# A change to a kernel

A Trainium2 kernel in Tile. Each change is traced through the code before it is run; then its result is given, and at the end why.

## The inputs

From the reference program:

~~~python
D_MODEL = 2048
BATCH = 1
SEQ = 512
DEPTH = 1
N_MIXERS = 4
D_FF = 4 * D_MODEL
NORM_EPS = 1e-6
FNET_GROUPS = 8
FNET_GC = D_MODEL // FNET_GROUPS
CONV_WIDTH = 31
GRID_W = 64
NA_HEADS = 16
NA_HEAD_DIM = D_MODEL // NA_HEADS
NA_WIN_H = 8
NA_WIN_W = 16
NA_QCOLS = 16
NA_KBAND = 2 * NA_WIN_W
S5_GC = 16
S5_GROUPS = D_MODEL // S5_GC
S5_STATE = 64
kernel_name = "hybrid_fnet_conformer_natten_s5_encoder"
~~~

The reference program's inputs, by name, type and shape:

~~~text
x: float32 [1, 512, 2048]
mix_norm: float32 [1, 2048]
fnet_w: float32 [1, 2048, 2048]
fnet_b: float32 [1, 2048]
conv_w_in: float32 [0, 2048, 4096]
conv_b_in: float32 [0, 4096]
conv_w_dw: float32 [0, 31, 2048]
conv_b_dw: float32 [0, 2048]
conv_ln_g: float32 [0, 2048]
conv_ln_b: float32 [0, 2048]
conv_w_out: float32 [0, 2048, 2048]
conv_b_out: float32 [0, 2048]
na_w_qkv: float32 [0, 2048, 6144]
na_q_gain: float32 [0, 128]
na_k_gain: float32 [0, 128]
na_rpb: float32 [0, 16, 15, 31]
na_w_o: float32 [0, 2048, 2048]
s5_w_in: float32 [0, 2048, 2048]
s5_a_re: float32 [0, 2, 128, 64]
s5_a_im: float32 [0, 2, 128, 64]
s5_log_dt: float32 [0, 2, 128]
s5_b_re: float32 [0, 2, 128, 64, 16]
s5_b_im: float32 [0, 2, 128, 64, 16]
s5_c_re: float32 [0, 2, 128, 16, 64]
s5_c_im: float32 [0, 2, 128, 16, 64]
s5_d: float32 [0, 128, 16]
s5_w_glu: float32 [0, 2048, 4096]
mlp_norm: float32 [1, 2048]
mlp_w1: float32 [1, 2048, 8192]
mlp_w2: float32 [1, 8192, 2048]
~~~

## The kernel

This version passes the check below.

~~~python
from contextlib import ExitStack
import numpy as np
import concourse.bass as bass
import concourse.tile as tile
from concourse import mybir
from concourse._compat import with_exitstack
F32 = mybir.dt.float32
F32R = mybir.dt.float32r
AF = mybir.ActivationFunctionType
ALU = mybir.AluOpType
P = 128
S = 512
D = 2048
DFF = 8192
G = 8
GC = D // G
EPS = 1e-6
NP = 258
NQ = 256
NT = P + 2 + P
NF = D // P
NE = 8
ZR = 40
AHEAD = 2
WARM = 10
WL0_AFTER = 11
FOLDS = (4, 5, 6, 7)
LOWS = (9, 9)
START = "zxc"
ADDED = (0, 1, 2)
SUM_AT = 5
HIGH0 = (6, 7)
SPLIT_WX = 11
X_COLS = 3
X_SPLIT = 5
HIGH1 = 2
LOW1 = (3, 3)
RAW_V = (0, 2, 4)
ORDERED = (mybir.EngineType.PE, mybir.EngineType.Activation, mybir.EngineType.DVE, mybir.EngineType.Pool)
NU = 64
BLK = 7 * 256
T1, T3, B11, T4, T2, B21, B22, B12 = range(8)
PRODUCTS = (("P1", 0, 0, B11), ("P2", 0, 1, B21), ("P4", 0, 2, T4), ("P6", 1, 2, T2), ("P7", 1, 0, T3), ("P5", 1, 1, T1), ("P3", 1, 3, B22))
ORTHO = 1.0 / float(np.sqrt(S * GC))
_A = np.arange(128)
_B = np.r_[128, 255:128:-1]
_GROUPS = np.arange(G)[:, None] * GC
_COLS = (_GROUPS[:, :, None] + np.stack([_A, _B])[None]).ravel()
_HALF = np.arange(128)
_FIRST = np.r_[_HALF, 128, 256 - _HALF[1:]]
_ORDER = np.r_[_FIRST, S - _FIRST[1:], 256]
_C1 = [("cc", P + 1), ("ss", P - 1)]
_C2 = [("tab", 4 * NT), ("zq", 1), ("sx", 1)]
_C3 = [("ex", G * P)]
def _offsets(parts):
    off, at = {}, 0
    for name, n in parts:
        off[name] = at
        at += n
    return off, at
def _constants():
    c = np.arange(P)
    odd = (c % 2).astype(np.float64)
    cc = np.cos(2 * np.pi * ((c[:, None] * c[None, :]) % GC) / GC)
    cc[0] = 1 - odd
    cc[:, 0] = 1 - odd
    ss = np.sin(2 * np.pi * ((c[:, None] * c[None, :]) % GC) / GC)
    c1 = [cc, odd[:, None], ss[:, 1:]]
    kp = np.r_[_HALF, 128, 0]
    kq = np.r_[128, _HALF[1:]]
    tabs = []
    for t in range(4):
        n = _ORDER.reshape(2, P, 2)[t // 2, :, t % 2, None]
        tabs += [np.cos(2 * np.pi * ((n * kp) % S) / S) * ORTHO, np.sin(2 * np.pi * ((n * kq) % S) / S) * ORTHO]
    zq = np.ones((P, 1))
    zq[0] = 0.0
    sx = np.where((np.arange(P)[:, None] % 16) < G, 1.0, -1.0)
    c2 = [*tabs, zq, sx]
    ex = np.zeros((P, G, P))
    for g in range(G):
        ex[g, g] = odd
        ex[32 + g, g] = odd
    c3 = [ex.reshape(P, G * P)]
    return [np.concatenate(v, 1).astype(np.float32) for v in ([np.eye(P)], c1, c2, c3)]
@with_exitstack
def fnet_mlp_kernel(ctx: ExitStack, tc, xt, xz, g2t, bt, wl, wx, w1, w2, c0, c1, c2, c3, act_d, out):
    nc = tc.nc
    small = ctx.enter_context(tc.tile_pool(name="small", bufs=1))
    wraw = ctx.enter_context(tc.tile_pool(name="wraw", bufs=2))
    wspl = ctx.enter_context(tc.tile_pool(name="wspl", bufs=2))
    tmp = ctx.enter_context(tc.tile_pool(name="tmp", bufs=1))
    mix = ctx.enter_context(tc.tile_pool(name="mix", bufs=2))
    ps = ctx.enter_context(tc.tile_pool(name="ps", bufs=8, space=bass.MemoryType.PSUM))
    keep = ctx.enter_context(tc.tile_pool(name="keep", bufs=1))
    def f32(t):
        return t.bitcast(F32)
    def bank():
        return ps.tile([P, 512], F32, name="ps")
    def load_w(src):
        raw = wraw.tile([P, D], F32, name="raw", tag="raw")
        nc.sync.dma_start(out=raw, in_=src)
        return raw
    def w_tiles():
        hi = wspl.tile([P, D], F32R, name="w_hi", tag="w_hi")
        lo = wspl.tile([P, D], F32R, name="w_lo", tag="w_lo")
        return hi, lo
    def split_w(raw, hi=None, lo=None):
        if hi is None:
            hi, lo = w_tiles()
        nc.scalar.copy(out=hi, in_=raw)
        nc.vector.tensor_tensor(out=lo, in0=raw, in1=f32(hi), op=ALU.subtract)
        return hi, lo
    def mm3(out_ps, l_hi, l_lo, r_hi, r_lo, start, stop):
        nc.tensor.matmul(out_ps, l_hi, r_hi, start=start, stop=False)
        nc.tensor.matmul(out_ps, l_hi, r_lo, start=False, stop=False)
        nc.tensor.matmul(out_ps, l_lo, r_hi, start=False, stop=stop)
    def rsqrt(v, r, y, t):
        nc.scalar.activation(out=t, in_=v, func=AF.Sqrt)
        nc.vector.reciprocal(out=y, in_=t)
        nc.vector.tensor_tensor(out=t, in0=y, in1=y, op=ALU.mult)
        nc.vector.tensor_tensor(out=t, in0=t, in1=v, op=ALU.mult)
        nc.vector.tensor_scalar(out=t, in0=t, scalar1=-0.5, scalar2=1.5, op0=ALU.mult, op1=ALU.add)
        nc.vector.tensor_tensor(out=r, in0=y, in1=t, op=ALU.mult)
        return r
    def in_program_order(first):
        info = mybir.DependencyInfo(mybir.DependencyClass.NoSync, mybir.DependencyReason.DATA)
        ahead = {}
        for ins in nc.cur_bb.bb.instructions[first:]:
            if ins.engine in ORDERED:
                if ins.engine in ahead:
                    tc.add_manual_dep(ins, ahead[ins.engine], info, reason="program order")
                ahead[ins.engine] = ins.name
    start = len(nc.cur_bb.bb.instructions)
    warm = small.tile([P, 1], F32, name="warm")
    nc.vector.memset(warm, 1.0)
    nc.scalar.activation(out=warm, in_=warm, func=AF.Sqrt)
    all_ones = small.tile([P, P], F32, name="all_ones")
    nc.vector.memset(all_ones, 1.0)
    idle_ps = bank()
    for _ in range(WARM):
        nc.tensor.matmul(idle_ps[:, :P], all_ones, all_ones, start=True, stop=True)
    sums = tmp.tile([P, D], F32, name="sums")
    c0_sb = small.tile([P, P + NF], F32, name="c0_sb")
    g2_sb = small.tile([P, NF], F32, name="g2_sb")
    b_sb = small.tile([P, NF], F32, name="b_sb")
    blk_a = ctx.enter_context(tc.tile_pool(name="blk_a", bufs=3, side="right"))
    def columns(n):
        t = blk_a.tile([P, 3602], F32R, name="cols", tag="blk_a")
        at = 0
        def take(w):
            nonlocal at
            at += w
            return t[:, at - w:at]
        return take
    take = [columns(i) for i in range(3)]
    p_hi = [take[0](NP) for g in range(G)]
    p_lo = [take[1](NP) for g in range(G)]
    qs = [take[g // 5](NQ) for g in range(15)] + [take[2](NQ)]
    q_hi, q_lo = qs[:G], qs[G:]
    xs = take[0](NP)
    wxs = take[2](D)
    ph = tc.alloc_tile_pool(name="ph", bufs=1, side="right")
    ph2 = tc.alloc_tile_pool(name="ph2", bufs=2, side="right")
    o1, n1 = _offsets(_C1)
    o2, n2 = _offsets(_C2)
    o3, n3 = _offsets(_C3)
    ident, g1_sb = c0_sb[:, :P], c0_sb[:, P:]
    c1_sb = ph.tile([P, n1], F32, name="c1_sb")
    c2_sb = ph.tile([P, n2], F32, name="c2_sb")
    ex_r = ph.tile([P, G * P], F32R, name="ex_r")
    x3 = [keep.tile([P, 3, S], F32, name="x3", tag="x3", bufs=5) for _ in range(5)]
    x1 = [x3[f // 3][:, f % 3] for f in range(NF - 1)] + [keep.tile([P, S], F32, name="x15", tag="x15")]
    xz_sb = ph.tile([P, 2 * S + 2], F32, name="xz_sb")
    z8 = ph.tile([P, S], F32R, name="z8")
    wx_raw = ph.tile([P, 256], F32, name="wx_raw")
    wx_hi = ph.tile([P, 256], F32R, name="wx_hi")
    wx_lo = ph.tile([P, 256], F32R, name="wx_lo")
    early_raw = []
    nc.sync.dma_start(out=c0_sb, in_=c0)
    nc.scalar.dma_start(out=x1[1], in_=xt[P:2 * P, :])
    for what in START:
        if what == "x":
            nc.sync.dma_start(out=x1[0], in_=xt[0:P, :])
        elif what == "z":
            nc.scalar.dma_start(out=xz_sb[0:ZR], in_=xz)
        elif what == "c":
            nc.sync.dma_start(out=c1_sb, in_=c1)
    for f in range(2, NF):
        nc.sync.dma_start(out=x1[f], in_=xt[f * P:(f + 1) * P, :])
        if f == WL0_AFTER:
            early_raw.append(load_w(wl[0]))
    nc.vector.memset(f32(ex_r), 0.0)
    nc.vector.memset(f32(z8), 0.0)
    nc.gpsimd.memset(f32(wxs), 0.0)
    nc.gpsimd.dma_start(out=ex_r[0:ZR], in_=c3[0:ZR, o3["ex"]:o3["ex"] + G * P])
    for t in [*p_hi, *p_lo, xs]:
        nc.gpsimd.memset(f32(t)[:, 257:NP], 0.0)
    nc.sync.dma_start(out=c2_sb, in_=c2)
    nc.sync.dma_start(out=wx_raw, in_=wx.rearrange("r (b c) -> (r b) c", b=8))
    early_raw.append(load_w(wl[1]))
    ccx = c1_sb[:, o1["cc"]:o1["cc"] + P + 1]
    ssx = c1_sb[:, o1["ss"]:o1["ss"] + P - 1]
    tab = c2_sb[:, o2["tab"]:o2["tab"] + 4 * NT]
    zq = c2_sb[:, o2["zq"]:o2["zq"] + 1]
    sx = c2_sb[:, o2["sx"]:o2["sx"] + 1]
    def chunk(v, t):
        return v.rearrange("p (h k q) -> p h q k", h=2, q=2)[:, t // 2, t % 2]
    H = D // 2
    raw = ph.tile([P, G, 4, 256], F32, name="raw")
    ms = ph.tile([P, 4, G], F32, name="ms")
    ones = ph.tile([P, 2], F32, name="ones")
    nc.vector.memset(ones, 1.0)
    nc.vector.memset(ms, 0.0)
    quads = [wspl.tile([P, D], F32, name=f"sq{i}", tag=("w_hi", "w_lo")[i]) for i in range(2)]
    added = [quads[i // 4][:, i % 4 * S:(i % 4 + 1) * S] for i in range(8)]
    def add_squares(g):
        if g in ADDED:
            i = 2 * ADDED.index(g)
            for k in (0, 1):
                if i + k:
                    nc.vector.tensor_tensor(out=added[0], in0=added[0], in1=added[i + k], op=ALU.add)
    def square_sums():
        vp = bank()[:, :8]
        for t in range(4):
            nc.tensor.matmul(vp[:, 2 * t:2 * t + 2], chunk(added[0], t), ones, start=True, stop=True)
        nc.vector.tensor_copy(out=ms[:, :, ADDED[0]], in_=vp.rearrange("p (t k) -> p t k", k=2)[:, :, 0])
    def transposes(g):
        if g in ADDED:
            return None
        tp = [bank(), bank()]
        for i in range(2):
            for t in range(4):
                o = (t % 2) * 256 + i * P
                nc.tensor.transpose(out=tp[t // 2][:, o:o + P], in_=chunk(x1[2 * g + i], t), identity=ident)
        return tp
    def squares(g, tp):
        if g in ADDED:
            i = 2 * ADDED.index(g)
            for k in (0, 1):
                nc.scalar.activation(out=added[i + k], in_=x1[2 * g + k], func=AF.Square)
            return
        for t in range(4):
            v = tp[t // 2][:, t % 2 * 256:t % 2 * 256 + 256]
            nc.scalar.activation(out=v, in_=v, func=AF.Square, accum_out=ms[:, t, g:g + 1])
    def fold_channels(g):
        xa, xb = x1[2 * g], x1[2 * g + 1]
        s = ph2.tile([P, S], F32, name="s", tag="s")
        ee = ph2.tile([P, S], F32, name="ee")
        oo = ph2.tile([P, S], F32, name="oo")
        ga = g1_sb[:, 2 * g:2 * g + 1]
        nc.scalar.mul(out=s, in_=xb, mul=g1_sb[:, 2 * g + 1:2 * g + 2])
        nc.vector.scalar_tensor_tensor(out=oo, in0=xa, scalar=ga, in1=s, op0=ALU.mult, op1=ALU.subtract)
        zeros = zero_rows() if g == 0 else iter([])
        next(zeros, None)
        nc.vector.scalar_tensor_tensor(out=ee, in0=xa, scalar=ga, in1=s, op0=ALU.mult, op1=ALU.add)
        next(zeros, None)
        return ee, oo
    def zero_rows():
        z0, z1 = xz_sb[0:ZR, 0:S], xz_sb[0:ZR, S:2 * S]
        nc.scalar.mul(out=z1, in_=z1, mul=xz_sb[0:ZR, 2 * S + 1:2 * S + 2])
        nc.vector.scalar_tensor_tensor(
            out=z0, in0=z0, scalar=xz_sb[0:ZR, 2 * S:2 * S + 1], in1=z1, op0=ALU.mult, op1=ALU.subtract
        )
        yield
        nc.scalar.copy(out=z8[0:ZR], in_=z0)
        nc.vector.tensor_tensor(out=z8[32:ZR], in0=z0[32:ZR], in1=f32(z8)[32:ZR], op=ALU.subtract)
        yield
    def channel_dft(g, ee, oo):
        banks = [bank(), bank()]
        for t in range(4):
            o = (t % 2) * 256 + P + 1
            nc.tensor.matmul(banks[t // 2][:, o:o + P - 1], chunk(oo, t), ssx, start=True, stop=True)
        yield
        for t in range(4):
            o = (t % 2) * 256
            pb = banks[t // 2]
            nc.tensor.matmul(pb[:, o:o + P + 1], chunk(ee, t), ccx, start=True, stop=False)
            nc.tensor.matmul(pb[:, o:o + P], chunk(z8, t), ex_r[:, g * P:(g + 1) * P], start=False, stop=True)
        yield banks
    def keep_raw(g, banks):
        for h in range(2):
            copy = nc.vector.tensor_copy if h == 0 and g in RAW_V else nc.scalar.copy
            copy(out=raw[:, g, 2 * h:2 * h + 2], in_=banks[h].rearrange("p (t k) -> p t k", t=2))
    def split_wx():
        nc.scalar.copy(out=wx_hi, in_=wx_raw)
        nc.vector.tensor_tensor(out=wx_lo, in0=wx_raw, in1=f32(wx_hi), op=ALU.subtract)
        for o, part in ((0, wx_hi), (32, wx_hi), (64, wx_lo)):
            nc.gpsimd.dma_start(out=wxs[o:o + 2 * G].rearrange("r (b c) -> r b c", b=8), in_=part)
    def scale_tables():
        mv = ph.tile([P, 4], F32, name="mv")
        nc.vector.reduce_sum(out=mv, in_=ms, axis=mybir.AxisListType.X)
        nc.vector.tensor_scalar(out=mv, in0=mv, scalar1=1.0 / D, scalar2=EPS, op0=ALU.mult, op1=ALU.add)
        r1 = rsqrt(mv, *(ph.tile([P, 4], F32, name=f"{v}1") for v in ("r", "y", "t")))
        for t in (1, 0, 2, 3):
            ts = tab[:, t * NT:(t + 1) * NT]
            if t % 3:
                nc.vector.tensor_scalar(out=ts, in0=ts, scalar1=r1[:, t:t + 1], scalar2=None, op0=ALU.mult)
            else:
                nc.scalar.mul(out=ts, in_=ts, mul=r1[:, t:t + 1])
    def parity_products(lhs, lo, width):
        bk = bank()
        outs = bk[:, 0:width], bk[:, width:2 * width]
        for odd in (1, 0):
            for t in (odd, 3 - odd):
                nc.tensor.matmul(outs[odd], lhs(t), tab[:, t * NT + lo:t * NT + lo + width], start=t < 2, stop=t >= 2)
        return outs
    def cos_columns(even, odd, tag="ee"):
        full = ph2.tile([P, NP], F32, name="full", tag=tag)
        nc.vector.tensor_tensor(out=full[:, 0:P], in0=even[:, 0:P], in1=odd[:, 0:P], op=ALU.add)
        nc.vector.tensor_tensor(out=full[:, P + 1:256], in0=even[:, 1:P], in1=odd[:, 1:P], op=ALU.subtract)
        nc.vector.tensor_tensor(
            out=full[:, P:257:P], in0=even[:, P:P + 2], in1=odd[:, P:P + 2], op=ALU.subtract
        )
        return full[:, :257]
    def sin_columns(even, odd):
        full = ph2.tile([P, NP], F32, name="full", tag="oo")
        nc.vector.tensor_tensor(out=full[:, 0:P], in0=odd, in1=even, op=ALU.add)
        nc.vector.tensor_tensor(out=full[:, P:256], in0=odd, in1=even, op=ALU.subtract)
        return full[:, :256]
    def odd_columns(odd_ps):
        odd = ph2.tile([P, P + 2], F32, name="odd", tag="odd", bufs=4)[:, :odd_ps.shape[1]]
        nc.scalar.copy(out=odd, in_=odd_ps)
        return odd
    def position_dft(g):
        cp = parity_products(lambda t: raw[:, g, t, 0:P], 0, P + 2)
        sp = parity_products(lambda t: raw[:, g, t, P:], P + 2, P)
        return cp, sp
    def position_columns(cp, sp):
        c_odd, s_odd = odd_columns(cp[1]), odd_columns(sp[1])
        return cos_columns(cp[0], c_odd), sin_columns(sp[0], s_odd)
    def position_split(g, fp, fq):
        nc.scalar.copy(out=p_hi[g][:, :257], in_=fp)
        nc.scalar.mul(out=q_hi[g], in_=fq, mul=zq)
        nc.vector.tensor_tensor(out=p_lo[g][:, :257], in0=fp, in1=f32(p_hi[g])[:, :257], op=ALU.subtract)
        nc.vector.scalar_tensor_tensor(out=q_lo[g], in0=fq, scalar=zq, in1=f32(q_hi[g]), op0=ALU.mult, op1=ALU.subtract)
    def fold_parts(raw_w, n):
        fw = sums[:, n % 2 * H:(n % 2 + 1) * H]
        nc.vector.tensor_tensor(out=fw, in0=raw_w[:, :H], in1=raw_w[:, H:], op=ALU.add)
        yield
        nc.vector.tensor_tensor(out=raw_w[:, :H], in0=raw_w[:, :H], in1=raw_w[:, H:], op=ALU.subtract)
        yield fw, raw_w[:, :H]
    def fold(f):
        if f < NF:
            return list(fold_parts(load_w(wl[f]), f))[1]
        return None
    def split_high(hi, src, parts=(0, 1)):
        w = src[0].shape[1]
        for i in parts:
            nc.scalar.copy(out=hi[:, i * w:(i + 1) * w], in_=src[i])
    def split_low(src, hi, lo, i):
        w = src[0].shape[1]
        cs = slice(i * w, (i + 1) * w)
        nc.vector.tensor_tensor(out=lo[:, cs], in0=src[i], in1=f32(hi[:, cs]), op=ALU.subtract)
    channels = {}
    pending = {}
    folded = {}
    w_split = {}
    folds = [fold_parts(v, n) for n, v in enumerate(early_raw)]
    def fold_step(i):
        v = next(folds[i // 2])
        if i % 2:
            folded[i // 2] = v
    def fillers(g):
        if g == SPLIT_WX:
            split_wx()
        for i in range(4):
            if g == FOLDS[i]:
                fold_step(i)
        if g == HIGH0[0]:
            w_split[0] = w_tiles()
        for i in range(2):
            if g == HIGH0[i]:
                split_high(w_split[0][0], folded[0], (i,))
        for i in range(2):
            if g == LOWS[i]:
                split_low(folded[0], *w_split[0], i)
    channels[0] = fold_channels(0)
    tps = {0: transposes(0)}
    dft0 = channel_dft(0, *channels.pop(0))
    next(dft0)
    tps[1] = transposes(1)
    for g in range(G):
        if g and g + 1 < G:
            tps[g + 1] = transposes(g + 1)
        if g + 1 < G:
            channels[g + 1] = fold_channels(g + 1)
        squares(g, tps.pop(g))
        if g == G - 1:
            scale_tables()
        if g >= AHEAD:
            keep_raw(g - AHEAD, pending.pop(g - AHEAD))
        add_squares(g)
        if g == SUM_AT and ADDED:
            square_sums()
        *_, pending[g] = dft0 if g == 0 else channel_dft(g, *channels.pop(g))
        fillers(g)
    fillers(8)
    for g in sorted(pending)[:-1]:
        keep_raw(g, pending.pop(g))
    fillers(9)
    banks_f = (bank(), bank())
    def linear_p(f, gs, mp):
        hi, lo = w_split[f]
        for g in gs:
            cs = slice(g * P, (g + 1) * P)
            mm3(mp[:, :NP], hi[:, cs], lo[:, cs], p_hi[g], p_lo[g], g == 0, False)
    def linear_x(f, mp):
        nc.tensor.matmul(mp[:, :NP], wxs[:, f * P:(f + 1) * P], xs, start=False, stop=True)
    def linear_q(f, gs, mq):
        hi, lo = w_split[f]
        for g in gs:
            cs = slice(H + g * P, H + (g + 1) * P)
            mm3(mq[:, :NQ], hi[:, cs], lo[:, cs], q_hi[g], q_lo[g], g == 0, g == G - 1)
    mp, mq = banks_f
    xcol = ph.tile([P, 4, 16, G], F32, name="xcol")
    src = raw[:, :, :, P].rearrange("p g t -> p t g").unsqueeze(2)
    pend = {g: position_dft(g) for g in range(2)}
    cols = {}
    for g in range(G + 1):
        if g < G:
            cols[g] = position_columns(*pend.pop(g))
        if g == 0:
            keep_raw(G - 1, pending.pop(G - 1))
            nc.vector.tensor_copy(out=xcol, in_=src.broadcast_to([P, 4, 16, G]))
        fillers(g + 10)
        if g == HIGH1:
            w_split[1] = w_tiles()
            split_high(w_split[1][0], folded[1], (0,))
        if g == HIGH1 + 1:
            split_high(w_split[1][0], folded[1], (1,))
        for i in range(2):
            if g == LOW1[i]:
                split_low(folded[1], *w_split[1], i)
        if g:
            position_split(g - 1, *cols.pop(g - 1))
        if g == X_COLS:
            full = cos_columns(even, odd_columns(odd), "s")
        if g == X_SPLIT:
            nc.scalar.mul(out=xs[:, :257], in_=full, mul=sx)
            nc.vector.scalar_tensor_tensor(
                out=xs[32:64, :257], in0=full[32:64], scalar=sx[32:64], in1=f32(xs)[32:64, :257], op0=ALU.mult, op1=ALU.subtract
            )
        if g + 2 < G:
            pend[g + 2] = position_dft(g + 2)
        if g == 0:
            even, odd = parity_products(lambda t: xcol[:, t].rearrange("p a b -> p (a b)"), 0, P + 2)
        if g:
            linear_p(0, [g - 1], mp)
            linear_q(0, [g - 1], mq)
        if g == G:
            linear_x(0, mp)
    nc.sync.dma_start(out=g2_sb, in_=g2t)
    nc.sync.dma_start(out=b_sb, in_=bt)
    ph2.release()
    ph.release()
    blk_b = ctx.enter_context(tc.tile_pool(name="blk_b", bufs=5, side="right"))
    def block(i):
        return (blk_a if i % 8 < 3 else blk_b).tile(
            [P, 2 * BLK], F32R, name="blk", tag="blk_a" if i % 8 < 3 else "blk_b"
        )
    total = bank()
    pairs = [None] * 8
    sq = [None] * NF
    def square(f):
        if f % 4 == 0:
            tile4 = mix.tile([P, 4, S], F32, name="sq", tag="mix")
            sq[f:f + 4] = [tile4[:, i] for i in range(4)]
        nc.scalar.activation(out=sq[f], in_=x1[f], func=AF.Square)
    def add_square(f):
        for t in range(4):
            nc.tensor.matmul(
                total[:, 2 * t:2 * t + 2], sq[f][:, t * P:(t + 1) * P], all_ones[:, :2],
                start=f == 0 and t == 0, stop=f == NF - 1 and t == 3, skip_group_check=True,
            )
    def split_pos(f):
        if f % 2 == 0:
            pairs[f // 2] = block(f // 2 + 3)
        o = (B21 if f % 2 else B11) * 256
        hi, lo = (pairs[f // 2][:, k * BLK + o:k * BLK + o + S] for k in range(2))
        nc.scalar.mul(out=hi, in_=x1[f], mul=g2_sb[:, f:f + 1])
        yield
        nc.vector.scalar_tensor_tensor(out=lo, in0=x1[f], scalar=g2_sb[:, f:f + 1], in1=f32(hi), op0=ALU.mult, op1=ALU.subtract)
        yield
    def sub(out, a, b):
        return nc.vector.tensor_tensor(out=out, in0=a, in1=b, op=ALU.subtract)
    def add(out, a, b):
        return nc.vector.tensor_tensor(out=out, in0=a, in1=b, op=ALU.add)
    def combined(t):
        return t[:, :6].rearrange("p (a b) k -> p a (b k)", a=2)[:, :, :S]
    def make_pair(i):
        t = mix.tile([P, 8, 256], F32, name="halves", tag="mix")
        for f in (2 * i, 2 * i + 1):
            to = t[:, B21:B22 + 1] if f % 2 else t[:, B11:B12 + 1:B12 - B11]
            nc.scalar.mul(out=to, in_=x1[f].rearrange("p (t k) -> p t k", t=2), mul=g2_sb[:, f:f + 1])
        sub(t[:, T1:T3 + 1], t[:, B12].unsqueeze(1).broadcast_to([P, 2, 256]), t[:, B11:B22 + 1:B22 - B11])
        sub(t[:, T2], t[:, B11], t[:, T3])
        sub(t[:, T4], t[:, B21], t[:, T2])
        hi, lo = (combined(pairs[i][:, k * BLK:(k + 1) * BLK].rearrange("p (s k) -> p s k", k=256)) for k in range(2))
        yield
        nc.scalar.copy(out=hi, in_=combined(t))
        yield
        sub(lo, combined(t), f32(hi))
        yield
    def evacuate(f, mp, mq):
        bf = b_sb[:, f:f + 1]
        xx = x1[f]
        both = bass.AP(tensor=mp.tensor, offset=mp.offset, ap=[mp.ap[0], (1, 2), (1, 256)])
        xv = xx.rearrange("p (t k) -> p t k", t=2)
        yield nc.vector.scalar_tensor_tensor(out=xv, in0=both, scalar=bf, in1=xv, op0=ALU.add, op1=ALU.add)
        yield nc.vector.tensor_tensor(out=xx[:, 1:256], in0=xx[:, 1:256], in1=mq[:, 1:256], op=ALU.subtract)
        yield nc.vector.tensor_tensor(out=xx[:, 256:511], in0=xx[:, 256:511], in1=mq[:, 1:256], op=ALU.add)
    raws = {}
    quads_of = {}
    def load_unit(n):
        if n < NU:
            raws[n] = load_w(w1[n])
    def prepare(n):
        if n >= NU:
            return
        if n < 4:
            quads_of[n] = split_w(raws.pop(n))
            return
        r = raws.pop(n).rearrange("p (s k) -> p s k", s=4)
        c = sums.rearrange("p (s k) -> p s k", s=4)
        hi = [keep.tile([P, 3, S], F32R, name="a_hi", tag="x3", bufs=5), wspl.tile([P, 4, S], F32R, name="b_hi", tag="w_hi")]
        lo = [keep.tile([P, 3, S], F32R, name="a_lo", tag="x3", bufs=5), wspl.tile([P, 4, S], F32R, name="b_lo", tag="w_lo")]
        nc.scalar.copy(out=hi[0], in_=r[:, :3])
        sub(c[:, 0], r[:, 3], r[:, 0])
        add(c[:, 2], c[:, 0], r[:, 2])
        add(c[:, 1], r[:, 3], r[:, 2])
        sub(c[:, 3], r[:, 1], c[:, 2])
        yield
        nc.scalar.copy(out=hi[1], in_=c)
        sub(lo[0], r[:, :3], f32(hi[0]))
        sub(lo[1], c, f32(hi[1]))
        quads_of[n] = hi, lo
        yield
    def multiply_plain(n, banks):
        hi, lo = quads_of.pop(n)
        for i, parts in enumerate(((0, 1), (3, 2))):
            for v in range(2):
                if n == 0:
                    banks[i, v] = bank()
                for k in range(2):
                    for j, part in enumerate(parts):
                        o = part * S + (2 * k + v) * P
                        b = pairs[2 * n + k]
                        at = (B21 if j else B11) * 256
                        mm3(
                            banks[i, v], hi[:, o:o + P], lo[:, o:o + P], b[:, at:at + S], b[:, BLK + at:BLK + at + S],
                            n == 0 and k == 0 and j == 0, n == 3 and k == 1 and j == 1,
                        )
    def multiply(n, banks):
        hi, lo = quads_of.pop(n)
        u = n % 4
        for name, part, slot, mov in PRODUCTS:
            if u == 0:
                banks[name] = bank()
            for v in range(2):
                out_ps = banks[name][:, v * 256:(v + 1) * 256]
                for k in range(2):
                    cs = slice((2 * k + v) * P, (2 * k + v + 1) * P)
                    w_hi, w_lo = hi[part][:, slot, cs], lo[part][:, slot, cs]
                    b = pairs[2 * u + k]
                    m_hi, m_lo = b[:, mov * 256:(mov + 1) * 256], b[:, BLK + mov * 256:BLK + (mov + 1) * 256]
                    first, end = u == 0 and k == 0, u == 3 and k == 1
                    for i, (w, m) in enumerate(((w_hi, m_hi), (w_hi, m_lo), (w_lo, m_hi))):
                        nc.tensor.matmul(
                            out_ps, w, m, start=first and v == 0 and i == 0, stop=end and v == 1 and i == 2, skip_group_check=True
                        )
    def first_copy(banks, act):
        nc.scalar.copy(out=act[:, 0], in_=banks["P1"])
    def gather(banks, act):
        c11, c21, c22, c12 = (act[:, i] for i in range(4))
        add(c12, banks["P6"], c11)
        add(c11, banks["P2"], c11)
        add(c22, banks["P7"], c12)
        add(c21, banks["P4"], c22)
        add(c12, banks["P5"], c12)
        add(c22, banks["P5"], c22)
        add(c12, banks["P3"], c12)
    def gather_plain(banks, act, r2):
        for i in range(2):
            for v in range(2):
                o = v * 256
                to = act[:, 1:3, o:o + 256] if i else act[:, 0:4:3, o:o + 256]
                two = [t.rearrange("p (t k) -> p t k", t=2) for t in (banks[i, v], r2)]
                nc.vector.scalar_tensor_tensor(out=to, in0=two[0], scalar=0.0, in1=two[1], op0=ALU.max, op1=ALU.mult)
    def activate(p, act, r2):
        for h in range(2 if p else 0):
            v = act[:, 2 * h:2 * h + 2].rearrange("p s (t k) -> p (s t) k", t=2)
            rr = r2[:, h * 256:(h + 1) * 256].unsqueeze(1).broadcast_to([P, 4, 256])
            nc.vector.scalar_tensor_tensor(out=v, in0=v, scalar=0.0, in1=rr, op0=ALU.max, op1=ALU.mult)
        nc.scalar.activation(out=act, in_=act, func=AF.Square)
        nc.scalar.dma_start(out=act_d[p].rearrange("p (s k) -> p s k", s=4), in_=act)
    folded[2] = fold(2)
    for f in range(NF):
        if f:
            mp, mq = bank(), bank()
            gs = range(G)
            linear_p(f, gs, mp)
            linear_x(f, mp)
            linear_q(f, gs, mq)
        if f > 1:
            add_square(f - 2)
        n = f + 2
        if n < NF:
            w_split[n] = w_tiles()
            split_high(w_split[n][0], folded[n])
        if f == NF - 1:
            list(prepare(0))
        ev = evacuate(f, mp, mq)
        for i in range(2):
            next(ev)
            if n < NF:
                split_low(folded[n], *w_split[n], i)
        for _ in ev:
            pass
        pos = split_pos(f) if f < 10 else iter([])
        next(pos, None)
        square(f)
        nc.sync.dma_start(out=out[f * P:(f + 1) * P, :], in_=x1[f])
        if f + 3 < NF:
            folded[f + 3] = fold(f + 3)
        next(pos, None)
        if f == NF - 3:
            load_unit(0)
            load_unit(1)
    add_square(NF - 2)
    add_square(NF - 1)
    load_unit(2)
    def norm_scale():
        v, r, y, t = (small.tile([P, 4], F32, name=f"n{i}") for i in range(4))
        nc.vector.tensor_scalar(
            out=v, in0=total[:, 0:8:2], scalar1=1.0 / D, scalar2=EPS, op0=ALU.mult, op1=ALU.add
        )
        rsqrt(v, r, y, t)
        wide = sums[:, :S]
        nc.scalar.copy(out=wide.rearrange("p (t k) -> p t k", t=4), in_=r.unsqueeze(2).broadcast_to([P, 4, P]))
        yield
        across = bank()
        for i in range(4):
            cs = slice(i * P, (i + 1) * P)
            nc.tensor.matmul(across[:, cs], wide[:, cs], ident, start=True, stop=True)
        r2 = keep.tile([P, S], F32, name="r2")
        nc.scalar.copy(out=r2, in_=across)
        yield r2
    loaded = {}
    ready = {}
    def load_act(p, t=None):
        if p < 16:
            loaded[p] = mix.tile([P, 4, S], F32, name="a_raw", tag="mix") if t is None else t
            nc.scalar.dma_start(out=loaded[p], in_=act_d[p].rearrange("p (s k) -> p s k", s=4))
    def split_act(p):
        if p >= 16:
            return
        src = loaded.pop(p)
        hi, lo = (block(2 * p + k + 3)[:, :4 * S].rearrange("p (s k) -> p s k", s=4) for k in range(2))
        nc.scalar.copy(out=hi, in_=src)
        sub(lo, src, f32(hi))
        ready[p] = hi, lo
    def positions(t, k):
        v = k % 2 * 256
        return t[:, 0:4:3, v:v + 256] if k < 2 else t[:, 1:3, v:v + 256]
    split2 = {}
    NG = 64
    def load2(m):
        if m < NG:
            raws[m] = load_w(w2[m])
    def prepare2(m):
        if m < NG:
            split2[m] = split_w(raws.pop(m))
    banks, act = {}, None
    done = None
    norm = norm_scale()
    for n in range(NU):
        p, u = divmod(n, 4)
        if n:
            load_unit(n + 2)
        if n == NU - 2:
            load2(0)
        if n == NU - 1:
            load2(1)
            load_act(0, mix.tile([P, 4, S], F32, name="a_raw", tag="mix"))
            load_act(1, sums.rearrange("p (s k) -> p s k", s=4))
        unit = prepare(n + 1)
        next(unit, None)
        if p:
            multiply(n, banks)
        else:
            multiply_plain(n, banks)
        if p and u == 3:
            act = mix.tile([P, 4, S], F32, name="act", tag="mix")
            first_copy(banks, act)
        next(unit, None)
        if n < 2:
            for f in ((10, 11), (12, 13, 14, 15))[n]:
                list(split_pos(f))
        if n == 0:
            next(norm)
        if n == 1:
            r2 = next(norm)
        if not p:
            for _ in zip(make_pair(2 * n), make_pair(2 * n + 1)):
                pass
        if n == NU - 1:
            prepare2(0)
            split_act(0)
            split_act(1)
        if u == 0 and done:
            activate(*done, r2)
            done = None
        if u == 3:
            if p:
                gather(banks, act)
            else:
                act = mix.tile([P, 4, S], F32, name="act", tag="mix")
                gather_plain(banks, act, r2)
            done = p, act
    activate(*done, r2)
    for m in range(NG):
        e, dp = divmod(m, 8)
        load2(m + 2)
        if dp in (0, 2):
            load_act(2 * e + 2 + dp // 2)
        prepare2(m + 1)
        if dp in (4, 6):
            split_act(2 * e + 2 + dp // 2 - 2)
        hi, lo = split2.pop(m)
        yp = [bank(), bank()]
        last = m == NG - 1
        order = [(k, u) for u in range(2) for k in range(8)] if last else [(k, u) for k in range(8) for u in range(2)]
        for k, u in order:
            cs = slice(k * 256 + u * P, k * 256 + (u + 1) * P)
            a_hi, a_lo = (positions(t, k % 4) for t in ready[2 * e + k // 4])
            mm3(yp[u], hi[:, cs], lo[:, cs], a_hi, a_lo, k == 0, k == 7)
        ys = keep.tile([P, 3, S], F32, name="ys", tag="x3", bufs=5)
        for u in range(2):
            nc.scalar.copy(out=ys[:, u], in_=yp[u])
            if last:
                nc.gpsimd.dma_start(out=out[(2 * dp + u) * P:(2 * dp + u + 1) * P, :], in_=ys[:, u], accum_op=ALU.add)
        if not last:
            to = out[2 * dp * P:(2 * dp + 2) * P, :].rearrange("(u p) s -> p u s", p=P)
            nc.gpsimd.dma_start(out=to, in_=ys[:, :2], accum_op=ALU.add)
    in_program_order(start)
def _quads(w):
    q = w.reshape(4, 2, 2, P, 16, 2, 2, P).transpose(4, 0, 3, 5, 2, 1, 6, 7)
    q = np.stack([q[:, :, :, 0, 0], q[:, :, :, 0, 1], q[:, :, :, 1, 1], q[:, :, :, 1, 0]], 3)
    return q.reshape(NU, P, D)
def kernel(**inputs):
    import concourse.bacc as bacc
    from concourse.bass_utils import run_bass_kernel_spmd
    x = np.asarray(inputs["x"])[0]
    wf = np.asarray(inputs["fnet_w"])[0][:, _COLS]
    w1 = np.asarray(inputs["mlp_w1"])[0][_COLS]
    w2 = np.asarray(inputs["mlp_w2"])[0][:, _COLS]
    g1 = np.asarray(inputs["mix_norm"])[0]
    xt = x.T[:, _ORDER]
    wf4 = wf.reshape(G, GC, NF, P)
    c0, c1, c2, c3 = _constants()
    xz = np.zeros((ZR, 2 * S + 2), x.dtype)
    for o in (0, 32):
        xz[o:o + G] = np.concatenate([xt[0::GC], xt[128::GC], g1[0::GC, None], g1[128::GC, None]], 1)
    arrays = {
        "xt": xt[_COLS],
        "xz": xz,
        "g2t": np.asarray(inputs["mlp_norm"])[0][_COLS].reshape(NF, P).T,
        "bt": np.asarray(inputs["fnet_b"])[0][_COLS].reshape(NF, P).T,
        "wl": np.stack([wf4[:, _A], wf4[:, _B]]).transpose(3, 2, 0, 1, 4).reshape(NF, P, D),
        "wx": np.concatenate([wf[0::GC], wf[128::GC]]),
        "w1": _quads(w1),
        "w2": w2.reshape(NE, 8, P, 8, 256).transpose(0, 3, 2, 1, 4).reshape(NE * 8, P, D),
        "c0": np.concatenate([c0, g1[_COLS].reshape(NF, P).T], 1),
        "c1": c1,
        "c2": c2,
        "c3": c3,
    }
    arrays = {f"in_{k}": np.ascontiguousarray(v) for k, v in arrays.items()}
    nc = bacc.Bacc("TRN2", target_bir_lowering=False, num_devices=1, dynamic_dma_scratch_size=4096)
    args = [
        nc.dram_tensor(k, v.shape, mybir.dt.from_np(v.dtype), kind="ExternalInput").ap()
        for k, v in arrays.items()
    ]
    args.append(nc.dram_tensor("act_d", (16, P, D), F32).ap())
    args.append(nc.dram_tensor("out_0", (D, S), F32, kind="ExternalOutput").ap())
    with tile.TileContext(nc) as tc:
        fnet_mlp_kernel(tc, *args)
    res = run_bass_kernel_spmd(nc, [arrays], core_ids=[0]).results[0]["out_0"]
    full = np.empty((S, D), np.float32)
    full[np.ix_(_ORDER, _COLS)] = res.T
    return full[None]
~~~

## The check

Each version is built for the chip and then run in the instruction-level simulator with its race detector on. The run must end, and the outputs must be finite and agree with the reference within bounds. A version can fail by a data race, a semaphore race, a deadlock, NaN or inf, wrong values, a read of memory that it has not written, or a refusal by the build. The simulator fills memory that was never written with NaN and refuses most reads of bytes that still belong to an earlier tile. Tile gives a tile its slot at its first write; tiles of one tag take their slots in the order in which the code first writes them, while other ready work may be reordered; a deadlock over slots is found when the kernel is built.

## Change 1, to the kernel above

~~~diff
--- before.py
+++ after.py
@@ -19,7 +19,6 @@
 NQ = 256
 NT = P + 2 + P
 NF = D // P
-NE = 8
 ZR = 40
 AHEAD = 2
 WARM = 10
@@ -38,9 +37,16 @@
 RAW_V = (0, 2, 4)
 ORDERED = (mybir.EngineType.PE, mybir.EngineType.Activation, mybir.EngineType.DVE, mybir.EngineType.Pool)
 NU = 64
+RUNS = [(1, 0, 1), (2, 0, 2), (3, 0, 3)] + [(p, 4 * j + p, 4) for j in range(3) for p in range(4)]
+RUNS += [(0, 12, 4), (1, 13, 3), (2, 14, 2), (3, 15, 1)]
+UNITS2 = [(i, p, q, q == at, q == at + n - 1) for i, (p, at, n) in enumerate(RUNS) for q in range(at, at + n)]
 BLK = 7 * 256
 T1, T3, B11, T4, T2, B21, B22, B12 = range(8)
+U1, U3, U2, U4, A11, A21, A22, A12 = range(8)
+PRODUCTS2 = (("P1", 0, 0, A11), ("P2", 0, 1, A21), ("P4", 0, 2, U4), ("P6", 1, 2, U2), ("P7", 1, 0, U3), ("P5", 1, 1, U1), ("P3", 1, 3, A22))
 PRODUCTS = (("P1", 0, 0, B11), ("P2", 0, 1, B21), ("P4", 0, 2, T4), ("P6", 1, 2, T2), ("P7", 1, 0, T3), ("P5", 1, 1, T1), ("P3", 1, 3, B22))
+ROW_AT = [61, 62, 63, 64, 66, 68, 69, 71, *range(73, 120, 2)]
+ASIDE_AT = (119, 121, 122, 124)
 ORTHO = 1.0 / float(np.sqrt(S * GC))
 _A = np.arange(128)
 _B = np.r_[128, 255:128:-1]
@@ -83,7 +89,7 @@
     c3 = [ex.reshape(P, G * P)]
     return [np.concatenate(v, 1).astype(np.float32) for v in ([np.eye(P)], c1, c2, c3)]
 @with_exitstack
-def fnet_mlp_kernel(ctx: ExitStack, tc, xt, xz, g2t, bt, wl, wx, w1, w2, c0, c1, c2, c3, act_d, out):
+def fnet_mlp_kernel(ctx: ExitStack, tc, xt, xz, g2t, bt, wl, wx, w1, w2, c0, c1, c2, c3, act_d, acc_d, out):
     nc = tc.nc
     small = ctx.enter_context(tc.tile_pool(name="small", bufs=1))
     wraw = ctx.enter_context(tc.tile_pool(name="wraw", bufs=2))
@@ -512,10 +518,10 @@
     raws = {}
     quads_of = {}
     def load_unit(n):
-        if n < NU:
-            raws[n] = load_w(w1[n])
+        if n < 2 * NU:
+            raws[n] = load_w(w1[n] if n < NU else w2[n - NU])
     def prepare(n):
-        if n >= NU:
+        if n >= 2 * NU:
             return
         if n < 4:
             quads_of[n] = split_w(raws.pop(n))
@@ -550,23 +556,21 @@
                             banks[i, v], hi[:, o:o + P], lo[:, o:o + P], b[:, at:at + S], b[:, BLK + at:BLK + at + S],
                             n == 0 and k == 0 and j == 0, n == 3 and k == 1 and j == 1,
                         )
-    def multiply(n, banks):
+    def multiply(n, banks, blocks, products, opening, closing):
         hi, lo = quads_of.pop(n)
-        u = n % 4
-        for name, part, slot, mov in PRODUCTS:
-            if u == 0:
+        for name, part, slot, mov in products:
+            if opening:
                 banks[name] = bank()
             for v in range(2):
                 out_ps = banks[name][:, v * 256:(v + 1) * 256]
-                for k in range(2):
+                for k, b in enumerate(blocks):
                     cs = slice((2 * k + v) * P, (2 * k + v + 1) * P)
                     w_hi, w_lo = hi[part][:, slot, cs], lo[part][:, slot, cs]
-                    b = pairs[2 * u + k]
                     m_hi, m_lo = b[:, mov * 256:(mov + 1) * 256], b[:, BLK + mov * 256:BLK + (mov + 1) * 256]
-                    first, end = u == 0 and k == 0, u == 3 and k == 1
+                    first, end = opening and v == 0 and k == 0, closing and v == 1 and k == 1
                     for i, (w, m) in enumerate(((w_hi, m_hi), (w_hi, m_lo), (w_lo, m_hi))):
                         nc.tensor.matmul(
-                            out_ps, w, m, start=first and v == 0 and i == 0, stop=end and v == 1 and i == 2, skip_group_check=True
+                            out_ps, w, m, start=first and i == 0, stop=end and i == 2, skip_group_check=True
                         )
     def first_copy(banks, act):
         nc.scalar.copy(out=act[:, 0], in_=banks["P1"])
@@ -592,7 +596,9 @@
             rr = r2[:, h * 256:(h + 1) * 256].unsqueeze(1).broadcast_to([P, 4, 256])
             nc.vector.scalar_tensor_tensor(out=v, in0=v, scalar=0.0, in1=rr, op0=ALU.max, op1=ALU.mult)
         nc.scalar.activation(out=act, in_=act, func=AF.Square)
-        nc.scalar.dma_start(out=act_d[p].rearrange("p (s k) -> p s k", s=4), in_=act)
+        for v in range(2):
+            to = act_d[2 * p + v].rearrange("q (s k) -> q s k", s=4)
+            nc.scalar.dma_start(out=to, in_=act[:, :, v * 256:(v + 1) * 256])
     folded[2] = fold(2)
     for f in range(NF):
         if f:
@@ -619,7 +625,9 @@
         pos = split_pos(f) if f < 10 else iter([])
         next(pos, None)
         square(f)
-        nc.sync.dma_start(out=out[f * P:(f + 1) * P, :], in_=x1[f])
+        p, h, v = f // 4, f % 4 // 2, f % 2
+        to = out[p].rearrange("q (s v k) -> q s v k", s=4, v=2)[:, :, v]
+        nc.sync.dma_start(out=to[:, 1:3] if h else to[:, 0:4:3], in_=x1[f].rearrange("q (t k) -> q t k", t=2))
         if f + 3 < NF:
             folded[f + 3] = fold(f + 3)
         next(pos, None)
@@ -645,54 +653,84 @@
         r2 = keep.tile([P, S], F32, name="r2")
         nc.scalar.copy(out=r2, in_=across)
         yield r2
-    loaded = {}
-    ready = {}
-    def load_act(p, t=None):
-        if p < 16:
-            loaded[p] = mix.tile([P, 4, S], F32, name="a_raw", tag="mix") if t is None else t
-            nc.scalar.dma_start(out=loaded[p], in_=act_d[p].rearrange("p (s k) -> p s k", s=4))
-    def split_act(p):
-        if p >= 16:
-            return
-        src = loaded.pop(p)
-        hi, lo = (block(2 * p + k + 3)[:, :4 * S].rearrange("p (s k) -> p s k", s=4) for k in range(2))
+    rows = {}
+    mixed = [None] * 32
+    def load_row(k):
+        rows[k] = mix.tile([P, 8, 256], F32, name="row", tag="mix")
+        nc.sync.dma_start(out=rows[k][:, A11:], in_=act_d[k].rearrange("q (s k) -> q s k", s=4))
+    def make_row(k):
+        t = rows.pop(k)
+        sub(t[:, U1:U3 + 1], t[:, A12].unsqueeze(1).broadcast_to([P, 2, 256]), t[:, A11:A22 + 1:2])
+        sub(t[:, U2], t[:, A11], t[:, U3])
+        sub(t[:, U4], t[:, A21], t[:, U2])
+        yield
+        mixed[k] = block(k + 11)
+        hi, lo = (mixed[k][:, i * BLK:(i + 1) * BLK] for i in range(2))
+        src = t[:, :A12].rearrange("p s k -> p (s k)")
         nc.scalar.copy(out=hi, in_=src)
+        yield
         sub(lo, src, f32(hi))
-        ready[p] = hi, lo
-    def positions(t, k):
-        v = k % 2 * 256
-        return t[:, 0:4:3, v:v + 256] if k < 2 else t[:, 1:3, v:v + 256]
-    split2 = {}
-    NG = 64
-    def load2(m):
-        if m < NG:
-            raws[m] = load_w(w2[m])
-    def prepare2(m):
-        if m < NG:
-            split2[m] = split_w(raws.pop(m))
+        yield
+    KEPT = (("P1", "P4", "P7", "P6"), ("P2", "P5", "P3"))
+    def parts_of(p):
+        yield acc_d[p][:, :4 * S]
+        yield acc_d[p][:, 4 * S:]
+    def put_aside(p, banks, anew):
+        tiles = [mix.tile([P, 4, S], F32, name="aside", tag="mix") for _ in KEPT]
+        for name, *_ in PRODUCTS2:
+            for t, names in zip(tiles, KEPT):
+                if name in names:
+                    nc.scalar.copy(out=t[:, names.index(name)], in_=banks[name])
+        for t, names, to in zip(tiles, KEPT, parts_of(p)):
+            src = t[:, :len(names)].rearrange("p s k -> p (s k)")
+            if anew:
+                nc.gpsimd.dma_start(out=to, in_=src)
+            else:
+                nc.gpsimd.dma_start(out=to, in_=src, accum_op=ALU.add)
+    def load_aside(p):
+        tiles = [mix.tile([P, 4, S], F32, name="aside", tag="mix") for _ in KEPT]
+        for t, names, src in zip(tiles, KEPT, parts_of(p)):
+            nc.sync.dma_start(out=t[:, :len(names)].rearrange("p s k -> p (s k)"), in_=src)
+        return tiles
+    def add_out(p, t):
+        nc.gpsimd.dma_start(out=out[p], in_=t.rearrange("p s k -> p (s k)"), accum_op=ALU.add)
+    def gather_aside(p, tiles):
+        (c11, c21, c22, c12), (b2, b5, b3) = ([t[:, i] for i in range(len(names))] for t, names in zip(tiles, KEPT))
+        add(c12, c12, c11)
+        add(c11, c11, b2)
+        add(c22, c22, c12)
+        add(c21, c21, c22)
+        add(c12, c12, b5)
+        add(c22, c22, b5)
+        add(c12, c12, b3)
+        add_out(p, tiles[0])
     banks, act = {}, None
     done = None
     norm = norm_scale()
-    for n in range(NU):
+    loads = {ROW_AT[k] - 1: k for k in range(32)}
+    makes = {ROW_AT[k]: k for k in range(32)}
+    asides = {}
+    for n in range(2 * NU):
         p, u = divmod(n, 4)
         if n:
             load_unit(n + 2)
-        if n == NU - 2:
-            load2(0)
-        if n == NU - 1:
-            load2(1)
-            load_act(0, mix.tile([P, 4, S], F32, name="a_raw", tag="mix"))
-            load_act(1, sums.rearrange("p (s k) -> p s k", s=4))
+        if n in loads:
+            load_row(loads[n])
         unit = prepare(n + 1)
         next(unit, None)
-        if p:
-            multiply(n, banks)
+        if n >= NU:
+            i, p, q, opening, closing = UNITS2[n - NU]
+            final = i >= len(RUNS) - 4
+            multiply(n, banks, mixed[2 * q:2 * q + 2], PRODUCTS2, opening, closing)
         else:
-            multiply_plain(n, banks)
-        if p and u == 3:
-            act = mix.tile([P, 4, S], F32, name="act", tag="mix")
-            first_copy(banks, act)
+            opening, closing, final = u == 0, u == 3, p > 0
+            if p:
+                multiply(n, banks, pairs[2 * u:2 * u + 2], PRODUCTS, opening, closing)
+            else:
+                multiply_plain(n, banks)
         next(unit, None)
+        row = make_row(makes[n]) if n in makes else iter([])
+        next(row, None)
         if n < 2:
             for f in ((10, 11), (12, 13, 14, 15))[n]:
                 list(split_pos(f))
@@ -700,53 +738,47 @@
             next(norm)
         if n == 1:
             r2 = next(norm)
-        if not p:
+        if n < 4:
             for _ in zip(make_pair(2 * n), make_pair(2 * n + 1)):
                 pass
-        if n == NU - 1:
-            prepare2(0)
-            split_act(0)
-            split_act(1)
-        if u == 0 and done:
+        if n <= NU and u == 0 and done:
             activate(*done, r2)
             done = None
-        if u == 3:
+        list(row)
+        if closing and n < NU:
+            act = mix.tile([P, 4, S], F32, name="act", tag="mix")
             if p:
+                first_copy(banks, act)
                 gather(banks, act)
             else:
-                act = mix.tile([P, 4, S], F32, name="act", tag="mix")
                 gather_plain(banks, act, r2)
             done = p, act
-    activate(*done, r2)
-    for m in range(NG):
-        e, dp = divmod(m, 8)
-        load2(m + 2)
-        if dp in (0, 2):
-            load_act(2 * e + 2 + dp // 2)
-        prepare2(m + 1)
-        if dp in (4, 6):
-            split_act(2 * e + 2 + dp // 2 - 2)
-        hi, lo = split2.pop(m)
-        yp = [bank(), bank()]
-        last = m == NG - 1
-        order = [(k, u) for u in range(2) for k in range(8)] if last else [(k, u) for k in range(8) for u in range(2)]
-        for k, u in order:
-            cs = slice(k * 256 + u * P, k * 256 + (u + 1) * P)
-            a_hi, a_lo = (positions(t, k % 4) for t in ready[2 * e + k // 4])
-            mm3(yp[u], hi[:, cs], lo[:, cs], a_hi, a_lo, k == 0, k == 7)
-        ys = keep.tile([P, 3, S], F32, name="ys", tag="x3", bufs=5)
-        for u in range(2):
-            nc.scalar.copy(out=ys[:, u], in_=yp[u])
-            if last:
-                nc.gpsimd.dma_start(out=out[(2 * dp + u) * P:(2 * dp + u + 1) * P, :], in_=ys[:, u], accum_op=ALU.add)
-        if not last:
-            to = out[2 * dp * P:(2 * dp + 2) * P, :].rearrange("(u p) s -> p u s", p=P)
-            nc.gpsimd.dma_start(out=to, in_=ys[:, :2], accum_op=ALU.add)
+        elif closing and final:
+            act = mix.tile([P, 4, S], F32, name="act", tag="mix")
+            first_copy(banks, act)
+            gather(banks, act)
+            add_out(p, act)
+        elif closing:
+            put_aside(p, banks, i < 4)
+        if n in ASIDE_AT:
+            asides[n] = load_aside(ASIDE_AT.index(n))
+        if n - 1 in asides:
+            gather_aside(ASIDE_AT.index(n - 1), asides.pop(n - 1))
     in_program_order(start)
 def _quads(w):
     q = w.reshape(4, 2, 2, P, 16, 2, 2, P).transpose(4, 0, 3, 5, 2, 1, 6, 7)
     q = np.stack([q[:, :, :, 0, 0], q[:, :, :, 0, 1], q[:, :, :, 1, 1], q[:, :, :, 1, 0]], 3)
     return q.reshape(NU, P, D)
+def _quads2(w):
+    q = w.reshape(16, 2, 2, P, 4, 2, 2, P).transpose(0, 4, 3, 5, 1, 2, 6, 7)
+    q = np.stack([q[:, :, :, 0, 0], q[:, :, :, 0, 1], q[:, :, :, 1, 1], q[:, :, :, 1, 0]], 3)
+    return q.reshape(16, 4, P, D)[[u[2] for u in UNITS2], [u[1] for u in UNITS2]]
+def assemble(res):
+    c = res.reshape(4, P, 4, 2, 256)
+    full = np.empty((S, D), np.float32)
+    rows = np.stack([np.stack([c[:, :, 0], c[:, :, 3]], 3), np.stack([c[:, :, 1], c[:, :, 2]], 3)], 1)
+    full[np.ix_(_ORDER, _COLS)] = rows.transpose(0, 1, 3, 2, 4, 5).reshape(D, S).T
+    return full
 def kernel(**inputs):
     import concourse.bacc as bacc
     from concourse.bass_utils import run_bass_kernel_spmd
@@ -769,7 +801,7 @@
         "wl": np.stack([wf4[:, _A], wf4[:, _B]]).transpose(3, 2, 0, 1, 4).reshape(NF, P, D),
         "wx": np.concatenate([wf[0::GC], wf[128::GC]]),
         "w1": _quads(w1),
-        "w2": w2.reshape(NE, 8, P, 8, 256).transpose(0, 3, 2, 1, 4).reshape(NE * 8, P, D),
+        "w2": _quads2(w2),
         "c0": np.concatenate([c0, g1[_COLS].reshape(NF, P).T], 1),
         "c1": c1,
         "c2": c2,
@@ -781,11 +813,10 @@
         nc.dram_tensor(k, v.shape, mybir.dt.from_np(v.dtype), kind="ExternalInput").ap()
         for k, v in arrays.items()
     ]
-    args.append(nc.dram_tensor("act_d", (16, P, D), F32).ap())
-    args.append(nc.dram_tensor("out_0", (D, S), F32, kind="ExternalOutput").ap())
+    args.append(nc.dram_tensor("act_d", (32, P, D // 2), F32).ap())
+    args.append(nc.dram_tensor("acc_d", (4, P, 7 * S), F32).ap())
+    args.append(nc.dram_tensor("out_0", (4, P, D), F32, kind="ExternalOutput").ap())
     with tile.TileContext(nc) as tc:
         fnet_mlp_kernel(tc, *args)
     res = run_bass_kernel_spmd(nc, [arrays], core_ids=[0]).results[0]["out_0"]
-    full = np.empty((S, D), np.float32)
-    full[np.ix_(_ORDER, _COLS)] = res.T
-    return full[None]
+    return assemble(res)[None]
~~~

### Trace

1. The diff, in order.
- `NE` goes; `RUNS`, `UNITS2`, `PRODUCTS2`, slots `U1..A12`, `ROW_AT` and `ASIDE_AT` arrive.
- The signature gains DRAM `acc_d`.
- `load_unit` and `prepare` run to 2*NU = 128; units from 64 read `w2`.
- `multiply` takes blocks, products and open/close flags; it uses 7 `ps` banks.
- `activate` stores two halves into `act_d[2p+v]`.
- The residual store goes to `out[p]`, shape (4,P,D), strided.
- The old second matmul (`load_act`, `split_act`, `ys`) goes; `load_row`, `make_row`, `put_aside`, `load_aside`, `gather_aside` and `add_out` come, on tags "mix" and `blk_a`/`blk_b`.
- The loop is merged. The host gains `_quads2`, `assemble` and new DRAM shapes.

2. Do the runs cover every product? p=0 has q 0-3, 4-7, 8-11, 12-15. p=1 has 0, 1-4, 5-8, 9-12, 13-15. p=2 has 0-1, 2-5, 6-9, 10-13, 14-15. p=3 has 0-2, 3-6, 7-10, 11-14, 15. Units: 6+48+10 = 64, each (p,q) once. There are 19 runs, `final` is i >= 15, and `i < 4` covers p = 1,2,3,0, each one's first run. So every `acc_d[p]` is written plainly before any accumulate.

3. Weight layout. `w.reshape(16,2,2,P,4,2,2,P)` gives hidden row q*512 + j*256 + k*128. The transpose (0,4,3,5,1,2,6,7) gives (q,p,P,b,j,k,v,col), and the stack picks (b,j) = 00,01,11,10, as `_quads` does. `[u[2]],[u[1]]` indexes (q,p). The activation row `act_d[2p+v]` holds v as the 128 sub-block and the slots carry half j, so block 2q+k pairs with weight k. `cs=(2k+v)*P` agrees.

4. `make_row`. The DMA fills slots 4..7 with c11,c21,c22,c12 = A11,A21,A22,A12. U1,U3 = A12-(A11,A22) through `A11:A22+1:2` = 4,6; U2 = A11-U3; U4 = A21-U2. These are the T formulas. The copy covers 7*256 = 1792 = BLK. Every slot of `t` is written before it is read, and the operands are SBUF fp32, or F32R as a rounded output for the matmul.

5. Are the rows ready before use? `ROW_AT` has 8+24 = 32 entries.
- q=0 is first used at n=64; rows 0,1 are made at 61,62.
- q=1 at 66: rows at 63,64. q=2 at 69: 66,68. q=3 at 73: 69,71.
- q=8 at 93: rows 16,17 at 89,91.
- q=15 at 121: rows 30,31 at 117,119.
`activate(15)` runs at n=64 (`n <= NU and u == 0`), and rows 30,31 load at 116,118. Row 0 loads at 60, with act 0 stored at n=4. Tile orders the DRAM write before the read.

6. Do the eight block slots get freed in time? `block(k+11)`: k=0..4 fall in blk_b, 5..7 in blk_a, the same rotation as the pairs. Row 0 at 61 takes pairs[0], last read at n=60. Row 2 at 63 takes pairs[2], last read at 61. Row 8 at 73 takes mixed[0]; q=0 is used at 64,65,67,70. Row 10 at 77 follows q=1's last use at 74. Rows 12,13 at 81,83 follow q=2's at 78. Rows 16,17 at 89,91 follow q=4's at 86. The margin stays constant to row 31.

7. The "mix" tag has two slots.
- n=60: act14 and row0. n=61: row1 takes act14's slot after its activation. n=63: row3 loads, row2 finishes in `list(row)`, then act15 is written.
- n=64: row3 is finished and act15 activated before `put_aside` needs both slots.
- n=68 holds row5 and row6; row6 is made at 69 before that closing.
- Middle: closings at 73,77,...,117 are odd, the row is made just before, and its load was at the even n.
- End: row31 is made at 119, then `load_aside(0)`, gathered at 120. n=121: act, then `load_aside(1)`.

8. n=122: `load_aside(2)` stands before `gather_aside(1)`, while both slots belong to aside 1. Is that a cycle? The waiting instructions are sync DMAs, and sync is not in `ORDERED`. `gather_aside(1)` consists of DVE adds and a Pool DMA; it needs no new mix tile and reads only what was loaded at 121. The first-write order is aside 1 then aside 2, which is kept. The adds and the Pool DMA are ready without the blocked load, release both slots, and the load follows. Unit loads also on sync do not depend on it in the other direction: the scheduler may place the ready ones first, and those behind feed only units 125 and later. No cycle. n=124: act, then aside 3 after `add_out`; gather at 125; acts at 126 and 127 follow.

9. PSUM. A run opens 7 of 8 banks, and the next opening takes the eighth and then the released ones. `put_aside` copies in PRODUCTS2 order on ACT, before later ACT work, so PE is freed in the order it asks. The start flag falls once per bank on v=0,k=0,i=0. The Trainium skill's PSUM page states that this clears the whole bank's bits over the quadrants written, so v=1's first write overwrites. A one-unit run (n=64, n=127) opens and closes correctly too.

10. Aside algebra. KEPT gives c11=P1, c21=P4, c22=P7, c12=P6 and b2,b5,b3. The adds are P6+P1, P1+P2, P7+c12, P4+c22, then P5 twice and P3: `gather` exactly. Linearity allows adding aside and final sums separately. `acc_d` parts are 2048 and 1536 columns, all written. The last `put_aside`s are at 105,109,113,117, before the loads at 119,121,122,124.

11. Accumulating DMAs. The skill's DMA page warns that an accumulate beside another access of the same bytes loses data unless the earlier semaphore is waited for. `out[p]` gets sync writes, then two Pool accumulates; `acc_d[p]` gets a write, accumulates, a load. All go through Tile-tracked DRAM tensors with overlapping access patterns, so waits are generated. Each row is at most 2048 fp32 elements, which the same page names as the CCE maximum, not above it.

12. Output layout. f = 4p+2h+v stores to slots 0,3 (h=0) or 1,2 (h=1), columns v*256. `assemble` stacks (c0,c3),(c1,c2) into (p,h,v,P,t,k), row p*512+h*256+v*128+q. It agrees with `gather`.

13. Other storage. `sums` is scratch of `prepare` only from n=3 on, after `wide` has been read by the norm at n=1; the old reuse by `load_act` is gone. x3 loses the `ys` user. Row, aside and act tiles are each 8 KiB, the old mix size, so space does not grow.

14. Weighing: the riskiest new access is `load_aside(2)` at n=122 over two occupied mix slots. It closes because `gather_aside(ASIDE_AT.index(n - 1), ...)` needs nothing from it and sync is outside `ORDERED`. The added rounding of a second seven-product scheme in fp32 with hi/lo splits should remain small. The forecast is a pass.

Verdict before the run: it passes the check (chance of passing: 85 in 100).

### Result

The version passed the check.

## Why change 1 passed

A near version deadlocked:

~~~text
DeadlockException: Deadlock detected!
Tile act_8371 (needed by I-8372, InstTensorCopy from kernel.py::576) is waiting for a slot of tag 'mix' of pool 'mix' (bufs=2); all of that tag's slots are held by row_8170, row_8276.
Tile ps_8413 (needed by I-8414, InstMatmult from kernel.py::572) is waiting for a slot of tag 'ps' (without tag= or offset=, a tile's tag is its name) of pool 'ps' (bufs=8); all of that tag's slots are held by ps_7963, ps_7976, ps_7989, ps_8002, ps_8015, ps_8028, ps_8041, ps_8400.
[cut]
~~~

From that version to this one:

~~~diff
--- before.py
+++ after.py
@@ -46,6 +46,6 @@
 PRODUCTS2 = (("P1", 0, 0, A11), ("P2", 0, 1, A21), ("P4", 0, 2, U4), ("P6", 1, 2, U2), ("P7", 1, 0, U3), ("P5", 1, 1, U1), ("P3", 1, 3, A22))
 PRODUCTS = (("P1", 0, 0, B11), ("P2", 0, 1, B21), ("P4", 0, 2, T4), ("P6", 1, 2, T2), ("P7", 1, 0, T3), ("P5", 1, 1, T1), ("P3", 1, 3, B22))
-ROW_AT = [61, 62, 63, 64, 66, 67, 69, 70] + [NU + 4 * (q - 4) + 8 + 2 * k for q in range(4, 16) for k in range(2)]
-ASIDE_AT = (NU + 46, NU + 50, NU + 54, NU + 57)
+ROW_AT = [61, 62, 63, 64, 66, 68, 69, 71, *range(73, 120, 2)]
+ASIDE_AT = (119, 121, 122, 124)
 ORTHO = 1.0 / float(np.sqrt(S * GC))
 _A = np.arange(128)
@@ -729,7 +729,4 @@
             else:
                 multiply_plain(n, banks)
-        if closing and final:
-            act = mix.tile([P, 4, S], F32, name="act", tag="mix")
-            first_copy(banks, act)
         next(unit, None)
         row = make_row(makes[n]) if n in makes else iter([])
@@ -750,11 +747,14 @@
         list(row)
         if closing and n < NU:
+            act = mix.tile([P, 4, S], F32, name="act", tag="mix")
             if p:
+                first_copy(banks, act)
                 gather(banks, act)
             else:
-                act = mix.tile([P, 4, S], F32, name="act", tag="mix")
                 gather_plain(banks, act, r2)
             done = p, act
         elif closing and final:
+            act = mix.tile([P, 4, S], F32, name="act", tag="mix")
+            first_copy(banks, act)
             gather(banks, act)
             add_out(p, act)
~~~

The tight place is n=63, in tag `mix` with `bufs=2`. Row 2 was loaded at n=62 and row 3 at n=63, so both slots are full when the closing unit wants `act`. The passing code runs `list(row)` first. That issues row 2's `nc.scalar.copy(out=hi, in_=src)` and `sub(lo, src, f32(hi))`, and only afterwards writes `act` with `first_copy`, so `act` takes row 2's slot. Row 3 is made at n=64, ahead of `put_aside`.

The near version wrote `act` before `make_row`. `in_program_order` chains ACT, so row 2's copy stood behind `first_copy`, and `first_copy` waited for row 2's slot. The message names `act_8371` waiting, with `row_8170` and `row_8276` holding. That these are rows 2 and 3 at n=63 is likely: seven held banks, `ps_7963` to `ps_8041`, fit the run opened at n=60. `ps_8400` and the waiting `ps_8413` fit the first two banks of n=64, short because P1's reader is stuck.

The deciding rule comes from the code and the stated slot behaviour: with ACT chained, a slot's release must not lie behind the write that needs it. The build stopped, so nothing reached a chip.

The trace in hindsight. Step 7 decided it: "row3 loads, row2 finishes in `list(row)`, then act15 is written" is exactly the order the near version lacked. The recounted values hold: 64 units in 19 runs, closings at 73 to 117, first uses of q at 66, 69, 73, 93 and 121, block releases at 86 and earlier. Step 14 ranked `load_aside(2)` at n=122 as riskiest; its closure through unchained sync DMAs holds in the build. The pass settles in the simulator the accumulate ordering of step 11 and the numeric error, which step 14 only guessed "should remain small". Chip behaviour was not run.

To carry over. When tiles of different roles share a two-slot tag and an engine is chained in program order, check at each new first write on that engine that the releasing reads on that engine come earlier in the code.
